# A change to a kernel

A Trainium2 kernel in raw Bass. Each change is traced through the code before it is run; then its result is given, and at the end why.

## The inputs

From the reference program:

~~~python
D_MODEL = 1024
BATCH = 1
SEQ = 512
DEPTH = 1
CHUNK = 64
LEFT_CHUNKS = 8
BAND = (LEFT_CHUNKS + 1) * CHUNK
Q_BLOCK = 128
MLA_HEADS = 8
MLA_Q_RANK = 256
MLA_KV_RANK = 128
MLA_NOPE = 64
MLA_ROPE = 32
MLA_QK = MLA_NOPE + MLA_ROPE
MLA_V = 64
ROPE_THETA = 10000.0
CA_HEADS = 8
CA_HEAD_DIM = 64
REL_CLIP = 128
D_MIX = MLA_HEADS * MLA_V + CA_HEADS * CA_HEAD_DIM
D_IN = MLA_Q_RANK + MLA_KV_RANK + MLA_ROPE + 3 * CA_HEADS * CA_HEAD_DIM
D_FF = 2816
CONV_WIDTH = 3
N_MOD = 6
EPS = 1e-6
NEG_INF = -1e30
PLE_DIM = 256
HEAD_DIM = 64
D_MIX_2 = D_MODEL
SB_HEADS = D_MIX_2 // 2 // HEAD_DIM
RET_HEADS = D_MIX_2 // 2 // HEAD_DIM
SB_WIDTH = SB_HEADS * HEAD_DIM
RET_WIDTH = RET_HEADS * HEAD_DIM
D_IN_2 = 3 * SB_WIDTH + 4 * RET_WIDTH
RET_CHUNK = 128
ROPE_BASE = 10000.0
N_EXPERTS = 32
TOP_K = 4
D_EXPERT = D_MODEL
SWIGLU_LIMIT = 7.0
SWIGLU_ALPHA = 1.702
MOE_BLOCK = 128
_drawn_inputs = setup_inputs
def setup_inputs(seed=0):
    out = dict(first_inputs(seed))
    for name, value in second_inputs(seed + 1).items():
        if name != "x":
            out[name + "_2"] = value
    return out
def setup_inputs(seed=0):
    import zlib
    import numpy as np
    out = dict(_drawn_inputs(seed))
    spreads = {}
    factors = {'g_q_latent': 5.261,
     'g_mla_q': 4.086,
     'g_mla_k': 5.913,
     'g_ca_q': 3.649,
     'g_ca_k': 4.397,
     'sb_q_gain_2': 4.136,
     'sb_k_gain_2': 4.453,
     'ret_q_gain_2': 3.098,
     'ret_k_gain_2': 3.193,
     'ret_gn_gain_2': 3.277,
     'ret_gn_bias_2': 8.282,
     'b_up_gate_2': 7.199,
     'b_down_2': 8.0,
     'g_ple_norm_2': 200.0,
     'b_router_2': 3.619}
    for name, (base, spread) in spreads.items():
        noise = np.random.default_rng([zlib.crc32(name.encode()), seed]).standard_normal(out[name].shape)
        drawn = base * np.exp(spread * noise) if base else spread * noise
        out[name] = __import__('jax').numpy.asarray(drawn.astype(out[name].dtype))
    for name, factor in factors.items():
        out[name] = (out[name] * factor).astype(out[name].dtype)
    return out
~~~

## The kernel

This version passes the check below. Parts that the changes do not touch are left out, as marked.

~~~python
import numpy as np
import concourse.bass as bass
from concourse import mybir
FP = mybir.dt.float32
BF = mybir.dt.bfloat16
FR = mybir.dt.float32r
I32 = mybir.dt.int32
U32 = mybir.dt.uint32
ALU = mybir.AluOpType
ACT = mybir.ActivationFunctionType
AX = mybir.AxisListType.X
P = 128
S = 512
NT = S // P
D = 1024
KT = D // P
# ... lines 17 to 26 left out
NE = 32
MAXSLOT = 50
TRASH = S
CW = 512
# ... lines 31 to 33 left out
HALVES = 2 * CHUNKS_E
SPLIT = list(range(HALVES))
# ... lines 36 to 41 stand in the diff
NV = VMK + 1
CWA = 2 * 2 * FB
VEC1, VEC2 = P, 256
VBA = VEC2 + 2 * FB
def constants():
    p = np.arange(P, dtype=np.float64)
    half1, half2 = ROPE // 2, HD // 2
    inv1 = 10000.0 ** (-np.arange(half1) / half1)
# ... lines 50 to 55 left out
    for par in range(2):
        for pair in range(H // 2):
            qdec[par * HD:(par + 1) * HD, pair] = np.exp(log_g[2 * pair + par] * (p + 1.0))[None]
            gch[par * HD:(par + 1) * HD, pair] = np.exp(log_g[2 * pair + par] * P)
    kdec = np.exp(log_g[None, :] * (P - 1 - p)[:, None])
    parts = [
        ("a", [("ident", np.eye(P)), ("inv1", np.tile(inv1, (P, 1))), ("inv2", np.tile(inv2, (P, 1)))]),
        ("b", [("strict", (p[None, :] < p[:, None]) * 1.0), ("negm", np.where(p[None, :] < p[:, None], 0.0, NEG)),
               ("dmat", dmat.reshape(P, -1)), ("qdec", qdec.reshape(P, -1)), ("kdec", kdec), ("gch", gch)]),
        ("c", [("tri", (p[:, None] <= p[None, :]) * 1.0), ("iota", np.tile(np.arange(S), (P, 1))),
# ... lines 66 to 72 stand in the diff
    for pack, entries in parts:
        start = at
# ... lines 75 to 79 left out
    return where, packs, np.concatenate(cols, axis=1).astype(np.float32)
def program(nc, g, out):
    where, packs, _ = constants()
    BASE = 16512
    KB = 1024
    names = [0]
    def at(off, shape, dt=FP, name=None):
        names[0] += 1
        return nc.alloc_sbuf_tensor_at(f"{name or 't'}_{names[0]}", shape, dt, offset=BASE + int(off))
# ... lines 89 to 95 left out
    C = [104 * KB]
    def take_C(shape, dt=FP, name=None):
        t = at(C[0], shape, dt, name)
        C[0] += -(-int(np.prod(shape[1:])) * 4 // 32) * 32
# ... lines 100 to 102 left out
    mod = take_C([P, 48], name="mod")
    stat = take_C([P, 96], name="stat")
    trig1 = take_C([P, NT, 2, ROPE // 2], name="trig1")
    trig2 = take_C([P, NT, 2, HD // 2], name="trig2")
    soft = take_C([P, 64], name="soft")
    hs = take_C([P, 416], name="hs")
    krope = take_C([P, NT, ROPE], name="krope")
    qtrig = take_C([P, NT, 4, ROPE // 2], name="qtrig")
    den = take_C([P, 8], name="den")
    cvec = take_C([P, 8], name="cvec")
    eps = take_C([P, 1], name="eps")
    one = take_C([P, 1], name="one")
    qs = take_C([P, 1], name="qs")
    assert C[0] <= 112 * KB, C[0]
    R = 112 * KB
# ... lines 118 to 205 left out
    junk3 = at(R + 32 * KB, [P, D], name="junk3")
# ... lines 207 to 215 stand in the diff
    stage_at = [16 * KB, 24 * KB, 48 * KB, 56 * KB, 0, 8 * KB, 32 * KB, 40 * KB, 64 * KB, 72 * KB, 80 * KB, 88 * KB]
    stage = [at(o, [P, HALF], name=f"stage{i}") for i, o in enumerate(stage_at)]
    w_lo = [at(o, [P, HALF], FR, name=f"w_lo{i}") for i, o in enumerate(stage_at)]
# ... lines 219 to 225 left out
    el = [at(R + (72 + 2 * i) * KB, [P, CW], name=f"el{i}") for i in range(2)]
# ... lines 227 to 233 stand in the diff
    def cc(n):
        return conc[:, where[n][0]:where[n][0] + where[n][1]]
    T = [96 * KB]
    def take_T(shape, dt=FP, name=None):
        t = at(T[0], shape, dt, name)
        T[0] += -(-int(np.prod(shape[1:])) * (2 if dt == BF else 4) // 32) * 32
        return t
    logits = take_T([P, NT, NE], name="logits")
# ... lines 242 to 252 left out
    slot_f = take_T([P, MAXSLOT], name="slot_f")
# ... lines 254 to 259 left out
    place_at = take_T([P, NT * 4], name="place_at")
    slot_of = take_T([P, NT * 4], name="slot_of")
    row_of = take_T([P, NT * 4], name="row_of")
    empty = take_T([P, MAXSLOT], name="empty")
    idx_tab = take_T([P, MAXSLOT], name="idx_tab")
    picked = take_T([P, 3], name="picked")
    gates = take_T([P, MAXSLOT], name="gates")
    idx_f = take_T([P, 4], name="idx_f")
# ... lines 268 to 276 stand in the diff
    assert T[0] <= 104 * KB, T[0]
    bank = [nc.alloc_psum_tensor(f"bank{i}", [P, 512], FP) for i in range(8)]
# ... lines 279 to 286 left out
    def cols(w, c0, n, k0=0, kn=None):
        kn = kn or w.shape[0] // P
# ... lines 289 to 318 left out
        for j, (k0, kn) in enumerate(DK):
# ... lines 320 to 327 left out
    ND = len(chunks)
# ... lines 329 to 339 left out
    before = [max((j for j in range(i) if place[j] == place[i]), default=None) for i in range(ND)]
# ... lines 341 to 493 left out
    FU, TK = list(told), list(uses)
# ... lines 495 to 508 left out
    sem = nc.alloc_semaphore
# ... lines 510 to 520 left out
    bank_taken = [sem(f"bank_taken{i}") for i in range(8)]
# ... lines 522 to 525 left out
        "constants_set", "bias_windows", "conv_taps", "stick_q_gain", "top_values", "gate_exp"))
    s_con, s_vrow, s_c, s_pos, s_rows1, s_ext, s_biasr = (sem(n) for n in (
# ... lines 528 to 536 stand in the diff
    s_ms, s_rt, s_nrm = sem("head_mean_square"), sem("head_rms"), sem("head_normed")
    s_max, s_P, s_pv = sem("row_max"), sem("probs"), sem("pv_done")
    s_msk = sem("stick_masked")
    s_o = sem("attention_out")
    s_conv, s_cg, s_act, s_xr = sem("conv_done"), sem("gate_silu"), sem("mlp_act"), sem("x_updated")
# ... lines 542 to 554 stand in the diff
    s_bdn = sem("down_bias_in")
    s_back = [sem(f"sum_back{t}") for t in range(NT)]
    s_last, s_lhot = sem("last_rows"), sem("last_hot")
    s_out = sem("final_rows")
    s_held = sem("held")
# ... lines 560 to 570 left out
    UP_BANKS = ((0, 1), (2, 3))
# ... lines 572 to 574 left out
    UP_SHAPE = (len(UP_BANKS), 2 * D // len(UP_BANKS))
# ... lines 576 to 587 left out
    def taken(eng, label):
        b, n, m = bank_of[label]
        eng.wait_ge((late_taken if label in late else bank_taken)[b], n)
    def take(ins, label):
        ins.then_inc((late_taken if label in late else bank_taken)[bank_of[label][0]], 1)
# ... lines 593 to 601 left out
        return bass.AP(tensor=ap1d.tensor, offset=ap1d.offset, ap=[[0, parts], [1, n]])
# ... lines 603 to 628 left out
    def top_before(i, h):
        n = SPLIT.index(h)
        if isinstance(i, int):
            left = [(j, k) for j in range(i + 1) for k in SPLIT if (k < 8 or j) and (j, k) < (i, h) and top_of(k) == top_of(h)]
            return left[-1] if left else None
        return (i, SPLIT[n - TOPS]) if n >= TOPS else (i - 1, SPLIT[max(m for m in range(len(SPLIT)) if m % TOPS == n)])
    def slot_at(i):
        return slice(i, i + 1) if isinstance(i, int) else bass.ds(i, 1)
    def n_slots(eng):
        return eng.value_load(nb_i[0:1, 0:1], min_val=NE, max_val=47)
    with nc.Block() as block:
        @block.sync
        def _(sp):
# ... lines 642 to 646 left out
            def vectors():
# ... lines 648 to 650 left out
                for name, r0 in (("g_ca_q", VCQ), ("g_ca_k", VCK), ("sb_q_gain_2", VSQ), ("sb_k_gain_2", VSK)):
                    for half in range(2):
                        sp.dma_start(vrow[0][r0:r0 + 1, half * HD:(half + 1) * HD], v[name]).then_inc(s_vrow, 16)
# ... lines 654 to 687 left out
            for n, c in enumerate((2, 5)):
                src = v["b_ada"][0, c * D:(c + 1) * D]
                sp.dma_start(gbias[:, n, :], row_bcast(src, D)).then_inc(s_gb, 16)
# ... lines 691 to 695 left out
            sp.dma_start(conb[:, :], v["consts"][:, packs["b"][0]:packs["b"][0] + packs["b"][1]]).then_inc(s_conb, 16)
# ... lines 697 to 699 left out
            sp.dma_start(ptok[:, :, :], v["p_2"][0, 0].rearrange("(t p) n -> p t n", p=P)).then_inc(s_ptok, 16)
            load(number[("ple",)])
            full(sp, ("S", 2, 4 * H - 1))
            sp.dma_start(gnrow[:, 0, :], row_bcast(v["ret_gn_gain_2"][0, :], CW)).then_inc(s_gn, 16)
            sp.dma_start(gnrow[:, 1, :], row_bcast(v["ret_gn_bias_2"][0, :], CW)).then_inc(s_gn, 16)
# ... lines 705 to 708 left out
            full(sp, ("oT", 3, NT - 1))
            sp.dma_start(grow_f[:, :], row_bcast(v["g_ffn_norm_2"][0, :], D)).then_inc(s_grf, 16)
# ... lines 711 to 717 stand in the diff
                    src = v["w_down_2"][0, bass.ds(e, 1), k0:k0 + 2 * P, :].rearrange("e (k p) n -> p (e k) n", p=P)
                else:
                    n, k = divmod(h, UP_HALVES)
                    kn, wide = UP_SHAPE
                    src = v["w_up_gate_2"][0, bass.ds(e, 1), k * kn * P:(k + 1) * kn * P, n * wide:(n + 1) * wide]
                    src = src.rearrange("e (k p) n -> p (e k) n", p=P)
                sp.dma_start(stage[h][:, :].rearrange("p (k n) -> p k n", k=src.shape[1]), src).then_inc(stage_in[h], 16)
            for h in range(8):
                if h == 0:
                    full(sp, ("ple", NT - 1, 1))
                elif h == 2:
                    full(sp, ("wout2", 0, NT - 1))
                elif h == 4:
                    full(sp, ("wout2", 1, NT - 1))
                expert(h, 0, False)
            sp.wait_ge(s_acc, 16 * NT)
            full(sp, ("router",))
            sp.wait_ge(s_hn, 16 * NT)
            sp.dma_start(bdn[:, :], v["b_down_2"][0]).then_inc(s_bdn, 16)
            sp.wait_ge(s_slots, 1)
            nb = n_slots(sp)
            with sp.Fori(1, nb) as i:
                e, d = slot_reg(sp, i), slot_reg(sp, i - 1)
                for h in range(HALVES):
                    if h == 8:
# ... lines 743 to 748 stand in the diff
                expert(h, d, True)
            for j in range(4):
                h = GATES_AT + j
                half_done(sp, nb - 1, h)
                src = cols(w["w_ple_gate_2"], j // 2 * CW, CW, j % 2 * (KT // 2), KT // 2)
                sp.dma_start(stage[h][:, :].rearrange("p (k n) -> p k n", k=KT // 2), src).then_inc(stage_in[h], 16)
            half_done(sp, nb - 1, 11)
# ... lines 756 to 762 left out
        def _(pool):
# ... lines 764 to 810 left out
            def gather():
                pool.indirect_dma_start(out=rows[:, :], out_offset=None, in_=hn_d[:, :],
                                        in_offset=bass.IndirectOffsetOnAxis(ap=idx_in[:, 0:1], axis=0),
                                        bounds_check=S - 1, oob_is_err=False).then_inc(s_got, 16)
            def scatter():
                pool.indirect_dma_start(out=acc_d[:, :], out_offset=bass.IndirectOffsetOnAxis(ap=idx_out[:, 0:1], axis=0),
# ... lines 817 to 819 left out
                pool.wait_ge(bank_full[7], k + FU[7])
# ... lines 821 to 830 stand in the diff
            pool.wait_ge(s_rows0, 1)
            pool.wait_ge(s_idx, 1)
            gather()
            pool.wait_ge(s_tab, 1)
            pool.wait_ge(s_got, 16)
# ... lines 836 to 838 left out
            pool.wait_ge(s_got, 32)
            index(idx_in, 2, 2)
            rows_turned(2)
# ... lines 842 to 853 stand in the diff
                scatter()
            pool.wait_ge(s_got, nb * 16 + 32)
            pool.wait_ge(s_scat, nb * 16)
            pool.wait_ge(bank_full[4], nb + (FU[4] - 1))
            pool.nop().then_inc(s_held, 1)
# ... lines 859 to 861 left out
        def _(act_e):
# ... lines 863 to 898 left out
            def hT_hi(nz, t):
                taken(act_e, ("xT", nz, t, 1))
                taken(act_e, ("xT", nz, t, 0))
                dst = (hT_top[0], hTs[0])[nz]
                fn(dst[:, :, t * P:(t + 1) * P], hT[:, :, t * P:(t + 1) * P], ACT.Copy).then_inc(s_thi, 1)
            def top(label, *hs_):
                for h in hs_:
# ... lines 906 to 908 left out
                    src, _, dst, kn, n = half_cols(label, h)
# ... lines 910 to 962 left out
            def out_T(kind, t):
                label = ("oT", kind, t)
                cols_t = slice(t * P, (t + 1) * P)
                b = full(act_e, label)
                if kind == 0:
                    take(fn(hT[:, 4:8, cols_t], blk3(b[:, :]), ACT.Copy), label)
                else:
# ... lines 970 to 975 stand in the diff
            copy_out(modrow[0][:, :], ("ada", 0))
            b = full(act_e, ("vecs",))
            fn(vec[:, 8:NV], b[:, 8:NV], ACT.Copy)
            fn(vec[:, VEC1:VEC1 + CWA], b[:, VEC1:VEC1 + CWA], ACT.Copy)
            take(fn(vec[:, VEC2:VEC2 + 2 * FB + 48], b[:, VEC2:VEC2 + 2 * FB + 48], ACT.Copy), ("vecs",))
# ... lines 981 to 984 left out
            for j, (a, dst) in enumerate(zip(ang, (trig1, trig2))):
                act_e.wait_ge(s_ang, j + 1)
                fn(dst[:, :, :, :], a[:, :, :, :], ACT.Sin).then_inc(s_trig, 1)
# ... lines 988 to 1043 left out
            def while_attending(s):
                if 8 <= s < 12:
                    cols_t = slice((s - 8) * P, (s - 7) * P)
                    fn(hT_top[1][:, 4:8, cols_t], hT[:, 4:8, cols_t], ACT.Copy).then_inc(s_ohi, 1)
# ... lines 1048 to 1053 left out
            def up_hi(c, gv):
# ... lines 1055 to 1061 left out
                fn(u_hi[gv][:, :, :], up_half(c, gv), ACT.Copy).then_inc(s_uhi, 1)
            up_hi(0, 0)
            up_hi(0, 1)
            def act_hi(k):
# ... lines 1066 to 1068 left out
                fn(act_top[k][:, :], act[:, k, :], ACT.Copy).then_inc(s_ahi, 1)
# ... lines 1070 to 1098 left out
            def raw_hi(t):
                for j in range(2):
                    b = full(act_e, ("xT", 2, t, j))
                    fn(hT_top[2][:, 4 * j:4 * j + 4, t * P:(t + 1) * P], blk3(b[:, :]), ACT.Copy).then_inc(s_rawhi, 1)
# ... lines 1103 to 1168 left out
            def tiles_T(dst, k):
                for j, b in enumerate((6, 7)):
                    act_e.wait_ge(bank_full[b], k + FU[b])
                    fn(dst[0][:, 4 * j:4 * j + 4, :], blk3(bank[b][:, :]), ACT.Copy).then_inc(s_xhi, 1)
            def split_hi(i, *hs_):
                for h in hs_:
                    src = half_in(act_e, i, h)
                    last = top_before(i, h)
# ... lines 1177 to 1182 stand in the diff
            def glu_line(i, j):
                act_e.wait_ge(bank_full[2 + j], FU[2 + j] + 1 + i)
                fn(el[j][:, :], bank[2 + j][:, :], ACT.Identity, bias=one[:, 0:1]).then_inc(bank_taken[2 + j], 1)
# ... lines 1186 to 1188 left out
            def output(i, n, scattered=None):
# ... lines 1190 to 1193 left out
                act_e.nop().then_inc(s_held, 1)
                fn(ey[:, n * CW:(n + 1) * CW], bank[4 + n][:, :], ACT.Copy,
                   scale=gates[:, bass.ds(i, 1)]).then_inc(bank_taken[4 + n], 1)
# ... lines 1197 to 1201 left out
            def columns3(t):
                label = ("xT", 3, t, 0)
                b = full(act_e, label)
                take(fn(hT[:, 0:4, t * P:(t + 1) * P], blk3(b[:, :]), ACT.Copy), label)
            def scaled3(t):
# ... lines 1207 to 1209 left out
                    act_e.wait_ge(s_zd, 16)
                    act_e.wait_ge(s_scat, 16)
# ... lines 1212 to 1218 stand in the diff
            columns3(0)
            square3(2)
# ... lines 1221 to 1231 left out
            split_hi(0, 4)
            tiles_T(xeT, 1)
            split_hi(0, 5)
            take(fn(gatesT[:, :], full(act_e, ("gT",))[0:NE, :], ACT.Copy), ("gT",))
            act_e.wait_ge(s_slots, 1)
            glu_gate(0, 0)
            glu_gate(0, 1)
# ... lines 1239 to 1256 stand in the diff
            fn(stat[:, 95:96], eps[:, 0:1], ACT.Sqrt)
            def last_rows(n):
                if n == 0:
                    act_e.wait_ge(s_tab, 1)
                act_e.wait_ge(bank_full[4 + n], nb + FU[4 + n])
                act_e.nop().then_inc(s_held, 1)
                fn(ea[:, n * CW:(n + 1) * CW], bank[4 + n][:, :], ACT.Copy, scale=gates[:, bass.ds(nb - 1, 1)]).then_inc(s_last, 1)
            def gate_top(j):
# ... lines 1265 to 1269 left out
                fn(gate_hi[j][:, :], src[:, :], ACT.Copy).then_inc(s_top, 1)
# ... lines 1271 to 1275 left out
            def columns(t):
# ... lines 1277 to 1283 left out
                fn(hT_top[3][:, 0:4, cols_t], hT[:, 0:4, cols_t], ACT.Copy).then_inc(s_thi, 1)
                taken(act_e, ("xT", 4, t, 1))
                fn(hT_top[3][:, 4:8, cols_t], hT[:, 4:8, cols_t], ACT.Copy).then_inc(s_thi, 1)
# ... lines 1287 to 1312 left out
        def _(pe):
            mm = nc.tensor.matmul
            def acquire(label):
                b, n, m = bank_of[label]
                if n > 1:
                    pe.wait_ge((late_taken if label in late else bank_taken)[b], n - 1)
# ... lines 1319 to 1344 left out
            def project(chunk_label, label, hi, lo, nz=None, then=None, within=None):
                for h in range(2):
                    pe.wait_ge(s_low, half_no[chunk_label, h] + 1)
                    _, wl, wh, kn, n = half_cols(chunk_label, h)
# ... lines 1349 to 1420 left out
            pe.nop().then_inc(s_done, len(COUNTED))
# ... lines 1422 to 1483 left out
            def half(a, h, c0, n):
# ... lines 1485 to 1512 left out
            for c in range(FB // 2):
                for gv in range(2):
                    pe.wait_ge(s_ulo, 2 * c + gv + 1)
                    for b2 in range(2):
                        b = acquire(("up", c, b2, gv))
                        for k in range(KT):
                            wh, wl = (a[gv][:, k, b2 * P:(b2 + 1) * P] for a in (u_hi, u_lo))
# ... lines 1520 to 1534 left out
            for n in range(2):
                for j, (k0, kn) in enumerate(DK):
                    for h in range(2):
                        pe.wait_ge(s_low, half_no[("down", n, j), h] + 1)
                        _, wl, wh, kh, _ = half_cols(("down", n, j), h)
# ... lines 1540 to 1580 left out
            def ret_out(n):
# ... lines 1582 to 1586 left out
                for pair in range(H // 2):
                    if n:
                        mm(b[:, pair * P:(pair + 1) * P], rqdT[:, pair, n * P:(n + 1) * P], state[n - 1][:, pair, :], start=True, stop=False,
                           skip_group_check=True)
                    for h in (2 * pair, 2 * pair + 1):
                        ins = mm(b[:, h * HD:(h + 1) * HD], rS[n % 2][:, h, :], rv[:, n, h * HD:(h + 1) * HD], start=n == 0, stop=True,
                                 skip_group_check=True)
                publish(ins, ("rO", n))
            pe.wait_ge(s_ptok, 16)
# ... lines 1596 to 1652 left out
            pe.wait_ge(s_route, 1)
# ... lines 1654 to 1657 left out
            def gates_T():
                pe.wait_ge(s_route, 2)
# ... lines 1660 to 1663 left out
            def turn(src, k):
                for j, b in enumerate((6, 7)):
                    pe.wait_ge(bank_taken[b], k + TK[b])
# ... lines 1667 to 1669 left out
            def fill(lhs, banks, i, h, k0, first, last):
                hi, lo = lhs
                n = CW * len(banks)
                wh, wl = (a[:, :].rearrange("p (k n) -> p k n", n=n) for a in (w_hi[top_of(h)], w_lo[h]))
                kn = KT // 2 * CW // n
                at_ = {b: CW * j for j, b in enumerate(sorted(banks))}
                pe.wait_ge(s_hi, split_no(i, h))
                if last:
                    pe.wait_ge(s_lo, split_no(i, h))
# ... lines 1679 to 1698 stand in the diff
                    n, k = divmod(h, UP_HALVES)
                    banks = UP_BANKS[n]
# ... lines 1701 to 1711 stand in the diff
                    pe.wait_ge(bank_taken[b], k + TK[b])
                for b in (4, 5):
                    pe.wait_ge(bank_taken[b], TK[b] + i)
                for j in range(4):
                    fill(eaT, (4, 5), at_, h0 + j, 2 * j, j == 0, j == 3)
            def turn_ea(i, k):
                for j in range(2):
                    pe.wait_ge(bank_taken[j], TK[j] + 1 + i)
                turn(ea, k)
            def slot_table():
# ... lines 1722 to 1727 left out
            pe.wait_ge(s_pick, 1)
# ... lines 1729 to 1732 left out
            pe.wait_ge(s_got, 16)
# ... lines 1734 to 1738 left out
            pe.wait_ge(s_got, 32)
            turn(rows, 1)
            pe.wait_ge(s_done, len(COUNTED) + len([h for h in COUNTED if h < 8]))
            pe.nop().then_inc(s_done, len([h for h in COUNTED if h >= 8]))
            pe.wait_ge(s_slots, 1)
            nb = n_slots(pe)
            with pe.Fori(1, nb) as i:
# ... lines 1746 to 1748 left out
                pe.wait_ge(s_got, 16 * i + 32)
                turn(rows, 2 * i + 1)
                down(i - 1, i, 8, 2 * i + 1)
            def down_bias(t, n):
                b = acquire(("add", t, n))
                mm(b[:, :], gatesT[:, t * P:(t + 1) * P], bdn[:, n * CW:(n + 1) * CW], start=True, stop=False)
            def add_last(t):
                for n in range(2):
# ... lines 1757 to 1762 stand in the diff
                down_bias(t, 0)
            pe.wait_ge(bank_taken[3], nb + TK[3])
            down_bias(1, 1)
            turn_ea(nb - 1, 2 * nb)
            down_bias(0, 1)
            down(nb - 1, nb, 0, 2 * nb + 1)
# ... lines 1769 to 1785 left out
            def gate(t):
                for n in range(2):
                    b = acquire(("gate", t, n))
                    for k in range(KT):
# ... lines 1790 to 1793 left out
                        wh, wl = (a[:, k % 4 * CW:(k % 4 + 1) * CW] for a in (gate_hi[j], w_lo[GATES_AT + j]))
# ... lines 1795 to 1805 left out
        def _(dve):
            link = Chain(dve, chain_v)
            ve = nc.vector
            dve.nop().then_inc(s_lo, BEHIND)
            tt, ts, stt = ve.tensor_tensor, ve.tensor_scalar, ve.scalar_tensor_tensor
            def norm(nz, columns=None, then=None):
# ... lines 1812 to 1819 left out
                for t in range(NT):
# ... lines 1821 to 1825 left out
                    ts(rows_of(nz)[t % 2][:, :], x[:, t, :], stat[:, 40 + k:41 + k], None, ALU.mult).then_inc(s_xn, 1)
# ... lines 1827 to 1837 left out
            def hT_lo(nz, t):
                cols_t = slice(t * P, (t + 1) * P)
                hi, lo = ((hT_top[0], hT_low), (hTs[0], hTs[1]))[nz]
                dve.wait_ge(s_thi, nz * NT + t + 1)
                tt(lo[:, :, cols_t], hT[:, :, cols_t], hi[:, :, cols_t].bitcast(FP), ALU.subtract).then_inc(s_tlo, 1)
            def low(label, *hs_):
                for h in hs_:
                    dve.wait_ge(s_top, half_no[label, h] + 1)
                    src, dst, hi, kn, n = half_cols(label, h)
# ... lines 1847 to 1853 left out
            def out_low(kind, t):
                cols_t = slice(t * P, (t + 1) * P)
                dve.wait_ge(s_ohi, 4 * kind + t + 1)
                if kind == 0:
                    tt(hT_low[:, 4:8, cols_t], hT[:, 4:8, cols_t], hT_top[1][:, 4:8, cols_t].bitcast(FP), ALU.subtract).then_inc(s_olo, 1)
                    return
                label = ("oT", kind, t)
                k0 = {1: 0, 2: 0, 3: 4}[kind]
                hi = hT_top[1][:, 0:4, cols_t] if kind == 1 else out_top[kind - 2][:, :, cols_t]
# ... lines 1863 to 1896 left out
            def attention(kind, PR, PT, o, also=None):
                for s in range(4 * H + OT_LAG[kind] + 1):
                    if s < 4 * H:
# ... lines 1900 to 1902 left out
                        if kind == 0:
# ... lines 1904 to 1907 left out
                            lo = max(t - 1, 0) * P
# ... lines 1909 to 1913 left out
                        elif kind == 1:
# ... lines 1915 to 1917 left out
                            ts(c, c, hs[:, 3 * 32 + s:3 * 32 + s + 1], None, ALU.mult).then_inc(s_max, 1)
# ... lines 1919 to 2163 left out
            def act_lo(k):
                dve.wait_ge(s_ahi, k + 1)
                tt(act_low[:, k, :], act[:, k, :], act_top[k][:, :].bitcast(FP), ALU.subtract).then_inc(s_alo, 1)
            for i in range(FB + 1):
# ... lines 2168 to 2171 left out
                if i < FB:
# ... lines 2173 to 2186 left out
                    dve.nop().then_inc(s_taps, 1)
# ... lines 2188 to 2200 left out
            def raw_lo(t):
# ... lines 2202 to 2209 left out
                dve.nop().then_inc(s_tlo, 1)
# ... lines 2211 to 2217 left out
            dve.nop().then_inc(s_xn, NT)
# ... lines 2219 to 2222 left out
            dve.wait_ge(s_conb, 16)
# ... lines 2224 to 2294 left out
            def ret_var(n):
# ... lines 2296 to 2298 left out
                ts(st, st, 1.0 / HD, EPS, ALU.mult, ALU.add).then_inc(s_ms, 1)
# ... lines 2300 to 2318 left out
            dve.wait_ge(s_gn, 32)
            dve.wait_ge(s_sg, 1)
            ret_gate(0)
            for n in range(NT):
# ... lines 2323 to 2332 left out
                if n:
# ... lines 2334 to 2352 stand in the diff
                b = full(dve, label)
# ... lines 2354 to 2357 left out
                if n:
                    dve.nop().then_inc(s_xr, 1)
# ... lines 2360 to 2362 left out
            def split_lo(i, *hs_):
                for h in hs_:
                    dve.wait_ge(s_hi, split_no(i, h))
                    tt(w_lo[h][:, :], stage[h][:, :], w_hi[top_of(h)][:, :].bitcast(FP), ALU.subtract).then_inc(s_lo, 1)
            dve.wait_ge(s_conc, 16)
            ve.tensor_copy(found3[:, :, 0], cc("tok_high"))
# ... lines 2369 to 2375 stand in the diff
            dve.wait_ge(s_grf, 16)
# ... lines 2377 to 2406 left out
            dve.nop().then_inc(s_lT, 1)
# ... lines 2408 to 2416 left out
            tt(gate4[:, :, :], top8[:, :, 0:4], top8[:, :, 0:1].broadcast_to([P, NT, 4]), ALU.subtract).then_inc(s_top8, 1)
# ... lines 2418 to 2422 left out
            ve.tensor_reduce(chosen[:, :, :], eq4[:, :, :, :].rearrange("p t k e -> p t e k"), AX, ALU.max).then_inc(s_route, 1)
            def rest_T(dst, n):
                for j, b in enumerate((6, 7)):
                    dve.wait_ge(s_xhi, n + j + 1)
                    k = slice(4 * j, 4 * j + 4)
                    tt(dst[1][:, k, :], blk3(bank[b][:, :]), dst[0][:, k, :].bitcast(FP), ALU.subtract).then_inc(bank_taken[b], 1)
# ... lines 2429 to 2431 left out
            tt(pick[:, :, :], bc(cc("iota")[:, 0:P], 1, [P, NT, P]), rank[:, :, 0:1].broadcast_to([P, NT, P]), ALU.is_equal).then_inc(s_pick, 1)
# ... lines 2433 to 2437 left out
            stt(idx_f[:, 0:1], picked[:, 2:3], cc("no_trash"), picked[:, 1:2], ALU.mult, ALU.add).then_inc(s_empty, 1)
            dve.wait_ge(s_empty, 1)
            ts(idx_f[:, 1:2], idx_f[:, 0:1], picked[:, 0:1], cc("trash"), ALU.add, ALU.add).then_inc(s_row, 1)
            dve.wait_ge(s_row, 1)
            ve.tensor_copy(idx_in[:, :], idx_f[:, 1:2]).then_inc(s_idx, 1)
# ... lines 2443 to 2469 left out
            ve.tensor_copy(nb_i[:, :], ends[:, NE - 1:NE]).then_inc(s_slots, 1)
# ... lines 2471 to 2477 left out
            ve.tensor_reduce(gate_of[:, :, :], gate_eq[:, :, :, :].rearrange("p t k e -> p t e k"), AX, ALU.add).then_inc(s_route, 1)
            tt(row_hot[:, :, :], bc(cc("iota")[:, 0:P], 1, [P, NT * 4, P]), bc(row_of[:, :], 2, [P, NT * 4, P]),
               ALU.is_equal).then_inc(s_tabin, 1)
            def read_table():
# ... lines 2482 to 2487 left out
                dve.nop().then_inc(s_tab, 1)
            def glu(i, j):
                e_ = ea[:, j * CW:(j + 1) * CW]
                dve.wait_ge(bank_taken[2 + j], TK[2 + j] + 1 + i)
                ts(el[j][:, :], el[j][:, :], -6.0, 8.0, ALU.max, ALU.min).then_inc(s_lin, 1)
                dve.wait_ge(s_lin, 4 * i + (2 * j + 1))
# ... lines 2494 to 2501 stand in the diff
            split_lo(0, 6, 7)
# ... lines 2503 to 2509 stand in the diff
                split_lo(i, 4, 5)
                rest_T(eaT, 4 * i)
                split_lo(i, 6, 7, 8, 9, 10, 11)
# ... lines 2513 to 2522 stand in the diff
                tt(w_lo[GATES_AT + j][:, :], stage[GATES_AT + j][:, :], gate_hi[j][:, :].bitcast(FP), ALU.subtract).then_inc(s_low, 1)
            def add(t):
# ... lines 2525 to 2531 left out
                dve.nop().then_inc(s_xr, 1)
            def scaled(t):
# ... lines 2534 to 2538 left out
                ts(xn_late[t % 2][:, :], x[:, t, :], stat[:, 40 + k:41 + k], None, ALU.mult).then_inc(s_xn, 1)
            def columns(t):
# ... lines 2541 to 2546 left out
                for j in range(2):
                    dve.wait_ge(s_thi, 2 * NT + 2 * t + j + 1)
                    ks = slice(4 * j, 4 * j + 4)
                    tt(hT_low[:, ks, cols_t], hT[:, ks, cols_t], hT_top[3][:, ks, cols_t].bitcast(FP), ALU.subtract).then_inc(s_tlo, 1)
            def finish(t, n):
# ... lines 2552 to 2554 left out
                cs = slice(n * CW, (n + 1) * CW)
# ... lines 2556 to 2599 left out
~~~

## The check

Each version is built for the chip and then run in the instruction-level simulator with its race detector on. The run must end, and the outputs must be finite and agree with the reference within bounds. A version can fail by a data race, a semaphore race, a deadlock, NaN or inf, wrong values, a read of memory that it has not written, or a refusal by the build. The simulator fills memory that was never written with NaN and refuses most reads of bytes that still belong to an earlier tile.

## Change 1, to the kernel above

~~~diff
--- before.py
+++ after.py
@@ -36,6 +36,7 @@
 TOPS = 6
 GATES_AT = 4
 BEHIND = len([h for h in SPLIT if h >= 8])
+PRE = 8
 S_MAX = 0.9999933123588562
 VC, VGA, VGM, VG2, VGF, VGP, VQL, VKL, VCQ, VCK, VSQ, VSK, VCB = 0, 8, 16, 24, 32, 40, 48, 50, 51, 52, 53, 54, 55
 VMQ, VMK = VCB + 2 * FB, VCB + 2 * FB + 1
@@ -66,7 +67,7 @@
                ("slots", np.tile(np.arange(MAXSLOT), (P, 1))), ("tok_low", p[:, None] + P * (np.arange(NT) % 2)[None, :]),
                ("tok_high", np.tile(2 * P * (np.arange(NT) // 2), (P, 1))),
                ("trash", TRASH + p[:, None]), ("no_trash", -(TRASH + p[:, None])), ("trash_next", TRASH + 1 + p[:, None]),
-               ("tok_next", p[:, None] + 1 + P * np.arange(NT)[None, :]), ("pmod", np.tile((p % 32)[:, None], (1, P)))]),
+               ("tok_next", p[:, None] + 1 + P * np.arange(NT)[None, :])]),
     ]
     where, cols, packs = {}, [], {}
     at = 0
@@ -207,9 +208,6 @@
     xn3 = [at(R + o * KB, [P, D], name=f"xn3_{i}") for i, o in enumerate((70, 74, 60, 64))]
     grow_f = at(R + 56 * KB, [P, D], name="grow_f")
     pp = at(R + 32 * KB, [P, NT, D], name="pp")
-    bsum = at(R, [NE, 2 * D], name="bsum")
-    brem = at(R + 12 * KB, [NE, 2 * D], name="brem")
-    btmp = at(R + 66 * KB, [NE, D], name="btmp")
     tmpx = at(R + 54 * KB, [P, CW], name="tmpx")
     zero = at(R + 62 * KB, [P, D], name="zero")
     HALF = CHUNK // 2
@@ -227,7 +225,8 @@
     pick = at(R + 80 * KB, [P, NT, P], BF, name="pick")
     found3 = at(R + 81 * KB, [P, NT, 3], BF, name="found3")
     last_hot = at(R + 80 * KB, [P, S], name="last_hot")
-    bias3 = at(R + 82 * KB, [3 * NE, 2 * D], BF, name="bias3")
+    bias_raw = at(R + 82 * KB, [P, CW], name="bias_raw")
+    bias_all = [at(R + o * KB, [P, CW], name=f"bias_all{i}") for i, o in enumerate((84, 80))]
     bdn = at(R + 68 * KB, [NE, D], name="bdn")
     gatesT = at(R + 86 * KB, [NE, S], name="gatesT")
     conc = at(R + 88 * KB, [P, packs["c"][1]], name="conc")
@@ -268,9 +267,9 @@
     idx_all = take_T([P, MAXSLOT], I32, name="idx_all")
     idx_in = take_T([P, 1], I32, name="idx_in")
     idx_out = take_T([P, 1], I32, name="idx_out")
-    hot = take_T([3 * NE, P], BF, name="hot")
     nb_i = take_T([P, 1], I32, name="nb_i")
     ones = take_T([P, P], BF, name="ones")
+    one_row = take_T([P, P], name="one_row")
     tri = take_T([P, P], BF, name="tri")
     cntp = take_T([P, NE], name="cntp")
     brt = take_T([P, NE], name="brt")
@@ -528,9 +527,9 @@
         "consts_in", "vectors_in", "c_in", "positions_in", "gain_rows_in", "bias_ext_in", "bias_windows_in"))
     s_x = [sem(f"x_in{t}") for t in range(NT)]
     s_part = sem("modulation_part")
-    s_gb, s_conb, s_gn, s_grf, s_wrt, s_ptok, s_conc, s_bsum = (sem(n) for n in (
+    s_gb, s_conb, s_gn, s_grf, s_wrt, s_ptok, s_conc, s_raw = (sem(n) for n in (
         "gate_bias_in", "consts_b_in", "group_norm_rows_in", "ffn_gain_row_in", "router_in", "p_in",
-        "consts_c_in", "expert_bias_in"))
+        "consts_c_in", "up_bias_in"))
     s_kz = sem("ca_keys_zeroed")
     s_ang, s_trig, s_srep = sem("angles"), sem("trig"), sem("silu_c_rep")
     s_mod, s_sq, s_xn = sem("modulation"), sem("x_rms"), sem("x_normed")
@@ -542,13 +541,15 @@
     s_rqd, s_kd, s_rsq, s_sg = sem("rqd"), sem("k_decayed"), sem("ret_squares"), sem("ret_gate")
     s_zero, s_zd, s_acc = sem("zeros"), sem("zeros_out"), sem("moe_sum_init")
     s_hn = sem("hn_rows_out")
-    s_route, s_slots, s_b3 = sem("choices_gates_parts"), sem("slot_table"), sem("expert_bias_split")
-    s_pick, s_idx, s_got, s_hotu = (sem(n) for n in (
-        "pick_built", "gather_index", "rows_gathered", "hot_up"))
+    s_route, s_slots = sem("choices_gates_parts"), sem("slot_table")
+    s_bc, s_pre = sem("bias_broadcast"), sem("bias_in_bank")
+    s_pick, s_idx, s_got = (sem(n) for n in (
+        "pick_built", "gather_index", "rows_gathered"))
     s_scat = sem("scattered")
     s_wg = sem("router_gained")
     s_rawhi, s_rms2 = sem("raw_columns_hi"), sem("mix_rows_rms")
     s_lT, s_rms3, s_xr3 = sem("logits_in_columns"), sem("rows_rms"), sem("rows_scaled")
+    s_one = sem("row_of_ones")
     s_next, s_rows0 = sem("pool_indices"), sem("rows_cleared")
     s_tabin, s_tab = sem("table_operands"), sem("table_ready")
     s_tri = sem("triangle_and_ones")
@@ -711,7 +712,10 @@
             sp.dma_start(wrt[:, :, :], w["w_router_2"].rearrange("(k p) n -> p k n", p=P)).then_inc(s_wrt, 16)
             sp.dma_start(brt[:, :], row_bcast(v["b_router_2"][0, :], NE)).then_inc(s_wrt, 16)
             sp.dma_start(conc[:, :], v["consts"][:, packs["c"][0]:packs["c"][0] + packs["c"][1]]).then_inc(s_conc, 16)
-            sp.dma_start(bsum[:, :], v["b_up_gate_2"][0]).then_inc(s_bsum, 16)
+            def up_bias(e):
+                src = v["b_up_gate_2"][0, e, :].rearrange("e (j n) -> (e j) n", n=CW)
+                sp.dma_start(bias_raw[0:P:NE, :], src).then_inc(s_raw, 16)
+            up_bias(slice(0, 1))
             def expert(h, e, down):
                 if down:
                     k0 = h % 4 * 2 * P
@@ -743,6 +747,11 @@
                         full(sp, ("table",))
                     half_done(sp, i - 1, h)
                     expert(h, e if h < 8 else d, h >= 8)
+                    if h == 3:
+                        sp.wait_ge(s_bc, 4 * i)
+                        up_bias(bass.ds(e, 1))
+            sp.wait_ge(s_bc, 4 * nb)
+            up_bias(slice(NE - 1, NE))
             d = slot_reg(sp, nb - 1)
             for h in range(4):
                 half_done(sp, nb - 1, h)
@@ -821,10 +830,16 @@
             def index(dst, s, n):
                 nc.gpsimd.tensor_copy(dst[:, :], idx_all[:, slot_at(s)]).then_inc(s_next, 1)
                 pool.wait_ge(s_next, n)
+            def bias_rows(i, b):
+                pool.wait_ge(s_raw, 16 * i + 16)
+                pool.wait_ge(s_pre, PRE + 4 * i + (b - 5))
+                pool.nop().then_inc(s_held, 1)
+                nc.gpsimd.partition_broadcast(bias_all[b % 2][:, :], bias_raw[b * NE:b * NE + 1, :]).then_inc(s_bc, 1)
             def output_stands(i):
                 pool.wait_ge(bank_taken[4], TK[4] + 1 + i)
                 pool.wait_ge(bank_taken[5], TK[5] + 1 + i)
                 pool.nop().then_inc(s_held, 1)
+            pool.nop().then_inc(s_bc, 4)
             for t in range(NT):
                 full(pool, ("wout2", 1, t))
             nc.gpsimd.memset(rows[:, :], 0.0).then_inc(s_rows0, 1)
@@ -842,12 +857,18 @@
             gather()
             pool.wait_ge(s_slots, 1)
             nb = n_slots(pool)
+            bias_rows(1, 0)
+            bias_rows(1, 1)
             with pool.Fori(1, nb) as i:
+                bias_rows(i, 2)
+                bias_rows(i, 3)
                 pool.wait_ge(s_got, 16 * i + 32)
                 index(idx_in, i + 2, 2 * i + 1)
                 rows_turned(2 * i + 2)
                 pool.nop().then_inc(s_held, 1)
                 gather()
+                bias_rows(i + 1, 0)
+                bias_rows(i + 1, 1)
                 pool.wait_ge(s_scat, 16 * i)
                 index(idx_out, i - 1, 2 * i + 2)
                 output_stands(i - 1)
@@ -970,6 +991,7 @@
                     dst = hT_top[1][:, 0:4, cols_t] if kind == 1 else out_top[kind - 2][:, :, cols_t]
                     fn(dst, blk3(b[:, :]), ACT.Copy).then_inc(s_ohi, 1)
             act_e.nop().then_inc(s_hi, BEHIND)
+            act_e.nop().then_inc(s_pre, PRE)
             act_e.wait_ge(s_mset, 2)
             b = full(act_e, ("cT",))
             take(fn(cvec[:, :], b[:, 0:8], ACT.Silu), ("cT",))
@@ -1177,6 +1199,11 @@
                     if last is not None:
                         half_done(act_e, *last)
                     fn(w_hi[top_of(h)][:, :], src[:, :], ACT.Copy).then_inc(s_hi, 1)
+            def bias_in(i, *banks):
+                for b in banks:
+                    act_e.wait_ge(bank_taken[b], TK[b] + i)
+                    act_e.wait_ge(s_bc, 4 * i + b + 1)
+                    fn(bank[b][:, :], bias_all[b % 2][:, :], ACT.Copy).then_inc(s_pre, 1)
             def glu_gate(i, j):
                 act_e.wait_ge(bank_full[j], FU[j] + 1 + i)
                 fn(ea[:, j * CW:(j + 1) * CW], bank[j][:, :], ACT.Sigmoid, scale=1.702)
@@ -1212,7 +1239,7 @@
                 fn(xn3[t][:, :], x[:, t, :], ACT.Copy, scale=stat[:, k:k + 1]).then_inc(s_xr3, 1)
             act_e.wait_ge(s_conc, 16)
             fn(tri[:, :], cc("tri"), ACT.Copy).then_inc(s_tri, 1)
-            act_e.wait_ge(s_b3, 1)
+            taken(act_e, ("oT", 3, NT - 1))
             split_hi(0, 0, 1, 2)
             square3(0)
             square3(1)
@@ -1239,18 +1266,23 @@
             split_hi(0, 6, 7)
             glu_parts(0)
             tiles_T(xeT, 2)
-            split_hi(1, 0, 1, 2, 3)
+            split_hi(1, 0, 1)
+            bias_in(1, 0, 1)
+            split_hi(1, 2, 3)
             nb = n_slots(act_e)
             with act_e.Fori(1, nb) as i:
                 split_hi(i, 4, 5)
                 tiles_T(eaT, 2 * i + 1)
+                bias_in(i, 2, 3)
                 split_hi(i, 6, 7, 8, 9)
                 glu_gate(i, 0)
                 glu_gate(i, 1)
                 split_hi(i, 10, 11)
                 glu_parts(i)
                 tiles_T(xeT, 2 * i + 2)
-                split_hi(i + 1, 0, 1, 2, 3)
+                split_hi(i + 1, 0, 1)
+                bias_in(i + 1, 0, 1)
+                split_hi(i + 1, 2, 3)
                 output(i - 1, 0, 16 * i)
                 output(i - 1, 1)
             tiles_T(eaT, 2 * nb + 1)
@@ -1679,20 +1711,20 @@
                     for b in banks:
                         for k in range(kn):
                             cs = slice(at_[b], at_[b] + CW)
-                            mm(bank[b][:, :], hi[:, k0 + k, :], wh[:, k, cs], start=False, stop=False)
-                            mm(bank[b][:, :], lo[:, k0 + k, :], wh[:, k, cs], start=False, stop=False)
-                            ins = mm(bank[b][:, :], hi[:, k0 + k, :], wl[:, k, cs], start=False, stop=k == kn - 1)
+                            mm(bank[b][:, :], hi[:, k0 + k, :], wh[:, k, cs], start=False, stop=False, skip_group_check=banks[0] < 4 and not isinstance(i, int))
+                            mm(bank[b][:, :], lo[:, k0 + k, :], wh[:, k, cs], start=False, stop=False, skip_group_check=banks[0] < 4 and not isinstance(i, int))
+                            ins = mm(bank[b][:, :], hi[:, k0 + k, :], wl[:, k, cs], start=False, stop=k == kn - 1, skip_group_check=banks[0] < 4 and not isinstance(i, int))
                         ins.then_inc(bank_full[b], 1)
                     return
                 for k in range(kn):
                     for b in banks:
-                        mm(bank[b][:, :], hi[:, k0 + k, :], wh[:, k, at_[b]:at_[b] + CW], start=first and k == 0, stop=False)
+                        mm(bank[b][:, :], hi[:, k0 + k, :], wh[:, k, at_[b]:at_[b] + CW], start=first and k == 0, stop=False, skip_group_check=banks[0] < 4 and not isinstance(i, int))
                     for b in banks:
-                        mm(bank[b][:, :], lo[:, k0 + k, :], wh[:, k, at_[b]:at_[b] + CW], start=False, stop=False)
+                        mm(bank[b][:, :], lo[:, k0 + k, :], wh[:, k, at_[b]:at_[b] + CW], start=False, stop=False, skip_group_check=banks[0] < 4 and not isinstance(i, int))
                 pe.wait_ge(s_lo, split_no(i, h))
                 for k in range(kn):
                     for b in banks:
-                        ins = mm(bank[b][:, :], hi[:, k0 + k, :], wl[:, k, at_[b]:at_[b] + CW], start=False, stop=False)
+                        ins = mm(bank[b][:, :], hi[:, k0 + k, :], wl[:, k, at_[b]:at_[b] + CW], start=False, stop=False, skip_group_check=banks[0] < 4 and not isinstance(i, int))
                 ins.then_inc(s_done, 1)
             def up(i, *hs_):
                 for h in hs_:
@@ -1701,11 +1733,16 @@
                     if h == 0:
                         for b in (6, 7):
                             pe.wait_ge(bank_taken[b], TK[b] + 1 if isinstance(i, int) else 2 * i + TK[b])
-                        pe.wait_ge(s_hotu, i + 1)
-                    if k == 0:
+                    if h == 0 and isinstance(i, int):
+                        pe.wait_ge(s_raw, 16)
+                        pe.wait_ge(s_one, 1)
+                        for b in range(4):
+                            pe.wait_ge(bank_taken[b], TK[b])
+                            mm(bank[b][:, :], one_row[b * NE:b * NE + 1, :], bias_raw[b * NE:b * NE + 1, :], start=True, stop=False)
+                    elif k == 0:
                         for b in banks:
-                            pe.wait_ge(bank_taken[b], TK[b] + i)
-                            mm(bank[b][:, :], hot[:, :], bias3[:, b * CW:(b + 1) * CW], start=True, stop=False)
+                            if not isinstance(i, int):
+                                pe.wait_ge(s_pre, PRE + 4 * i + (b - 3))
                     fill(xeT, banks, i, h, k * len(UP_BANKS), False, k == UP_HALVES - 1)
             def down(i, at_, h0, k):
                 for b in (6, 7):
@@ -1757,6 +1794,7 @@
                     b = bank[bank_of[("add", t, n)][0]]
                     publish(mm(b[:, :], last_hot[:, t * P:(t + 1) * P], ea[:, n * CW:(n + 1) * CW], start=False, stop=True), ("add", t, n))
             pe.wait_ge(s_bdn, 16)
+            pe.wait_ge(s_pre, 4 * nb + (PRE - 2))
             taken(pe, ("gT",))
             for t in range(2):
                 pe.wait_ge(bank_taken[2 * t], nb + TK[2 * t])
@@ -2334,19 +2372,6 @@
                     out_low(3, n - 1)
             out_low(3, NT - 1)
             ve.memset(zero[:, :], 0.0).then_inc(s_zero, 1)
-            dve.wait_ge(s_bsum, 16)
-            for c in range(2):
-                part_ = slice(c * D, (c + 1) * D)
-                for k in range(3):
-                    b3 = bias3[k * NE:(k + 1) * NE, part_]
-                    if k:
-                        left, before = (bsum, btmp) if k == 1 else (brem, bsum)
-                        back3 = before[:, :] if k == 1 else before[:, part_]
-                        link(ve.tensor_tensor(brem[:, part_], left[:, part_], back3, ALU.subtract))
-                    link(ve.tensor_copy(b3, (brem if k else bsum)[:, part_]))
-                    if k < 2:
-                        link(ve.tensor_copy(bsum[:, part_] if k else btmp[:, :], b3))
-            dve.nop().then_inc(s_b3, 1)
             low(("wout2", 1), 0)
             def residual2(n, t):
                 label = ("wout2", n, t)
@@ -2369,7 +2394,7 @@
             ve.tensor_copy(found3[:, :, 1], cc("tok_low"))
             ve.memset(found3[:, :, 2], 1.0)
             ve.memset(ones[:, :], 1.0)
-            ts(hot[:, :], cc("pmod")[0:3 * NE, :], 0.0, None, ALU.is_equal).then_inc(s_hotu, 1)
+            ve.memset(one_row[:, :], 1.0).then_inc(s_one, 1)
             dve.wait_ge(s_wrt, 32)
             tt(wrt[:, :, :], wrt[:, :, :], bc(vec[:, VGF:VGF + KT], 2, [P, KT, NE]), ALU.mult).then_inc(s_wg, 1)
             split_lo(0, 0, 1, 2)
@@ -2494,8 +2519,6 @@
                 stt(el[j][:, :], e_, S_MAX, el[j][:, :], ALU.min, ALU.mult).then_inc(s_lin, 1)
                 dve.wait_ge(s_lin, 4 * i + (2 * j + 2))
                 stt(e_, bank[j][:, :], 7.0, el[j][:, :], ALU.min, ALU.mult).then_inc(bank_taken[j], 1)
-            def hot_row(dst, s_, s):
-                ts(dst[:, :], cc("pmod")[0:3 * NE, :], slot_f[0:3 * NE, slot_at(s_)], None, ALU.is_equal).then_inc(s, 1)
             dve.wait_ge(s_slots, 1)
             split_lo(0, 4, 5)
             read_table()
@@ -2503,7 +2526,6 @@
             glu(0, 0)
             glu(0, 1)
             rest_T(xeT, 2)
-            hot_row(hot, 1, s_hotu)
             split_lo(1, 0, 1, 2, 3)
             nb = n_slots(dve)
             with dve.Fori(1, nb) as i:
@@ -2513,10 +2535,10 @@
                 glu(i, 0)
                 glu(i, 1)
                 rest_T(xeT, 4 * i + 2)
-                hot_row(hot, i + 1, s_hotu)
                 split_lo(i + 1, 0, 1, 2, 3)
             rest_T(eaT, 4 * nb)
             link(ve.tensor_copy(idx_f[:, 2:3], idx_all[:, bass.ds(nb - 1, 1)]))
+            dve.wait_ge(s_pre, 4 * nb + (PRE - 2))
             ts(last_hot[:, :], cc("iota"), idx_f[:, 2:3], None, ALU.is_equal).then_inc(s_lhot, 1)
             def gate_low(j):
                 dve.wait_ge(s_top, len(half_no) + j + 1)
~~~

### Trace

1. The hunks in order.
- `PRE = 8` is added. The `pmod` constant leaves pack c.
- `bsum`, `brem`, `btmp` and `bias3` go. `bias_raw` takes R+82..84 KB, and `bias_all` takes R+84..86 (even banks) and R+80..82 (odd banks).
- `hot` (256 B) is replaced by `one_row` (512 B).
- Semaphores `s_raw`, `s_bc`, `s_pre`, `s_one` are added. `s_bsum`, `s_b3`, `s_hotu` go.
- Sync: `up_bias` runs before the experts, at h == 3 of each trip, and once after the loop.
- Pool: `bias_rows` and a nop of 4 on `s_bc`.
- Scalar: a nop of 8 on `s_pre`, `bias_in` into banks 0..3, and the wait on `s_b3` becomes `taken(("oT", 3, NT - 1))`.
- Tensor: slot 0 gets four K=1 bias products, later slots accumulate onto Scalar's data, and a `s_pre` wait is added in the tail.
- Vector: the three-way bias split and `hot_row` go; `one_row` is set; a `s_pre` wait stands before `last_hot`.

2. Shapes of the load. `v["b_up_gate_2"][0, e, :]` is [1, 2048]. Splitting by n=512 gives [4, 512], and e has size 1, so merging e with j is one stride of 512. The destination `bias_raw[0:P:NE, :]` names partitions 0, 32, 64, 96. Does the partition step matter? The Trainium skill (DMA: Bandwidth & Descriptors) warns about partition steps in dims other than the leading one; here the step is in dim 0. Row j is the bias of bank j, since up half h = 4n+k uses banks `UP_BANKS[n]`, with columns n*1024 onward.

3. `s_raw` counts. The first load gives 16. Trip i raises it to 16i+16. The load after the loop raises it to 16nb+16. Pool waits `16 * i + 16` for slot i: 32 for i=1, and 16nb+16 for i=nb, which the final load supplies. Can two loads share the semaphore in flight? Trip i waits `s_bc` 4i, and for i > 1 that count follows Pool's wait for 16i. For i=1, `half_done(sp, 0, 3)` follows Tensor's `wait_ge(s_raw, 16)`. Neither overlaps.

4. `s_bc` counts. The nop gives 4; row b of slot i leaves 4+4(i-1)+b+1 = 4i+b+1, exactly Scalar's wait. Sync's 4i before overwriting with slot i means slot i-1 row 3: 4(i-1)+4 = 4i. At i=1 the wait 4 is met by the nop alone. What protects slot 0's rows from the overwrite? All four bias products are issued at h == 0, ahead of half 3, and `half_done(sp, 0, 3)` precedes the load; matmuls complete in program order per the skill's TensorE page. That closes it.

5. `s_pre` counts. The nop gives 8; `bias_in(i, b)` leaves 8+4(i-1)+b+1 = PRE+4i+b-3. Tensor waits PRE+4i+(b-3), equal. Pool waits PRE+4i+(b-5), the copy of b-2, the last reader of the same `bias_all[b % 2]`. For slot 1: 7 and 8 are met by the nop; 9 and 10 by the copies of banks 0 and 1. For slot 2 row 0: 11, the copy of bank 2 of slot 1. Right for a middle trip as well.

6. Banks before Scalar's write. Vector's `glu(i, j)` and Scalar's `glu_line` bring `bank_taken` to TK+1+i. `bias_in(i+1, 0, 1)` waits TK+i+1, and `bias_in(i, 2, 3)` waits TK+i, both after slot i or i-1 is read. Tensor no longer waits `bank_taken` itself, but `s_pre` follows it. No two engines meet in one bank.

7. Accumulating onto Scalar's data. The PSUM page warns that ScalarE writes neither set nor clear `has_written`, so a nonzero seed survives only where the bits are set. Who sets them? Slot 0's `mm(..., start=True, stop=False)` writes all 128 partitions and 512 columns of banks 0..3. Inside the loop the printed products into those banks are `start=False`; turns use banks 6 and 7, down uses 4 and 5. The bits stay set, so every trip adds. The flags also name `skip_group_check` for these dynamic slots, and slot 0 opens its groups itself.

8. Slot 0 operands. `one_row` and `bias_raw` are both FP32 with K=1 at partitions 0, 32, 64, 96, which are legal row tile starts. Each product has its own bank. `s_one` and `s_raw` 16 cover both operands. The hoisting makes h == 0 wait `TK[b]` for banks 2 and 3 too. If a label between halves 0 and 4 used bank 2 or 3, this would hang or mix data. The bank assignment and Tensor lines 1734 to 1738 are left out, so this remains an unseen risk.

9. Memory under `bias_all[1]`: `pick` (80..81) and `found3` (from 81). Pool's first odd broadcast comes after its `s_tab` and `s_idx` waits. `s_idx` follows Vector's use of `picked`, hence the product of `pick` and `found3`; `s_tab` follows the table read. Both tenants are dead. `last_hot` reuses 80..82: Vector waits 4nb+PRE-2 = PRE+4nb+1-3, the copy of slot nb bank 1, the last reader.

10. Early write of `bias_raw`. The old `bias3` covered 82..86 and was written before the `wout2` residuals, so the operands of `wout2` cannot lie there. The new DMA is ordered after `full(("oT", 3, NT - 1))`, when the last gated rows have already been turned. The remaining earlier tenants are in lines left out.

11. Does the cross-engine loop close? Pool in trip i, before its scatter, needs Sync's load of slot i+1. That needs `half_done(i, 0..3)` and Sync's own trip i, whose h 8..11 wait only for Tensor's trip i-1. Tensor's up(i, 0) needs `bias_in(i, 0, 1)`, supplied by Pool's trip i-1. `bias_in(i, 2, 3)` needs Pool's rows at the top of trip i, after scatter(i-2), whose output Scalar made at the end of trip i-1. Scalar's `output(i - 1, 0, 16 * i)` needs scatter(i-2), already behind. No cycle among these.

12. One more order: `bias_in(i, 2, 3)` follows `tiles_T(eaT, 2 * i + 1)`, which needs `turn_ea(i-1, 2i)`. This is safe if Tensor turns before half 4. Lines 1746 to 1748 are left out; Scalar and Vector split only 4 and 5 before consuming `eaT`, which is consistent with a turn between halves 3 and 4.

13. Tail. Scalar's last trip writes banks 0 and 1 for slot nb, where nothing accumulates. Tensor waits `4 * nb + (PRE - 2)` before `down_bias`, whose `start=True` overwrites. Sync's last load stands before the loads of the final down halves, and its wait 4nb is met at the top of Pool's last trip.

14. Removed waits. `s_b3` followed `out_low(3, NT - 1)`; `taken(("oT", 3, NT - 1))` waits for that same read. `bsum`, `brem`, `btmp` no longer exist, so nothing else there needs order. `hot`'s waits went with `hot`. Slot 0 is always expert 0, as the old `hot` for 0 also assumed. `one_row` adds 256 B; the total under `T[0] <= 104 * KB` cannot be formed.

15. `partition_broadcast` takes one SBUF row at partitions 0, 32, 64, 96 and writes SBUF only, so no PSUM rule is touched. The Trainium skill does not say more about its source partition. `bias_in` writes PSUM as fp32, which is legal.

16. Weighing: no printed line yields a fault. The riskiest access is the accumulation onto Scalar-written banks, closed by slot 0's full-bank `start=True` products. The residual risks are the unseen bank labels of step 8, the unseen turn position of step 12, and the broadcast's operand rules. The forecast is a pass.

Verdict before the run: it passes the check (chance of passing: 72 in 100).

### Result

The version failed with a data race.

~~~text
RaceCondition: Serialization hazard (Pool instruction with Q7 core 2 reading SBUF partitions 32-47 then Pool instruction with Q7 core 0 reading SBUF partitions 32-47): the earlier instruction completes at semaphore $228 >= 48 and engine Pool has only waited for $228 >= 32 when the current instruction issues; two Q7 cores both reading, or both writing, the same 16 SBUF partitions at the same time can corrupt data and hang the Pool engine (seen on trn2 hardware). Make the Pool engine wait for the earlier instruction's completion before it issues the current one.
Earlier instruction:
I-828 :  PL DMACopy out=[dt.float32@rows_217_265_set:[[1024, 128], [1, 1024]]] in=[dt.float32@hn_rows_set:[[1024, 640], [1, 1024]], dt.int32@idx_in_263_311_set:[[1, 128], [1, 1]], R[Pool_val_511_826]] queue=qPoolDynamic mode=Copy oob_is_err=False cce_op=AluOpType.bypass single_packet=False ant_dge_precooked=False  update:S[rows_gathered]+=16
Current instruction:
I-846 :  PL PartitionBroadcast out=[dt.float32@bias_all1_231_279_set:[[512, 128], [1, 512]]] in=[dt.float32@bias_raw_229_277_set+16384:[[512, 1], [1, 512]]] isa_opcode=240 verify=True op_name=PartitionBroadcast _channels=128  update:S[bias_broadcast]++1
~~~

## Trying a fix

The message sets the third `gather()` (`$228 >= 48`, earlier instruction; core 2 reads `idx_in` on partitions 32-47) against the new broadcast of `bias_rows(1, 1)` (core 0 reads `bias_raw` at 16384 = 32 * 512, partition 32). Pool has waited only for 32. Added calls after `gather()` set it off. Slot i's rows need `s_got` at 16 * i + 32: 48 for slot 1, and 16 * i + 48 for slot i + 1. The same slip stands at the trip top after `scatter()`, which needs `s_scat` 16 * i, and in reverse: `index` reads all partitions right after a broadcast, with no wait on `s_bc`. Waiting inside `bias_rows`, before and after the broadcast, covers every call; row b finishes at 4 * i + b + 1.

~~~diff
--- before.py
+++ after.py
@@ -832,8 +832,10 @@
                 pool.wait_ge(s_next, n)
             def bias_rows(i, b):
+                pool.wait_ge(s_got, 16 * i + 32)
                 pool.wait_ge(s_raw, 16 * i + 16)
                 pool.wait_ge(s_pre, PRE + 4 * i + (b - 5))
                 pool.nop().then_inc(s_held, 1)
                 nc.gpsimd.partition_broadcast(bias_all[b % 2][:, :], bias_raw[b * NE:b * NE + 1, :]).then_inc(s_bc, 1)
+                pool.wait_ge(s_bc, 4 * i + b + 1)
             def output_stands(i):
                 pool.wait_ge(bank_taken[4], TK[4] + 1 + i)
@@ -861,4 +863,5 @@
             bias_rows(1, 1)
             with pool.Fori(1, nb) as i:
+                pool.wait_ge(s_scat, 16 * i)
                 bias_rows(i, 2)
                 bias_rows(i, 3)
~~~

Every broadcast now follows the completed gather and scatter before it, and every later Pool instruction follows the broadcast. The waits name work Pool has already issued, so they should close no cycle. The `s_scat` count is the one the same trip already waits for; its first 16 likely comes before the loop, since Scalar's `scaled3` waits for it too. No space changes. The remaining risk is a second fault behind the first, in the bank seeding or left-out lines. Chance of passing: 66 in 100.

The patched version passed the check.

The run confirms that the fault is gone, in the simulator only, as the patched version was not run on a chip. The order is real but exceeds the need: row 0 starts at partition 0, so slot rows do not all "need `s_got`", and its overlap with the gather is lost. "Covers every call" is too wide: the scatter is met by the wait at the trip top. No hunk was tested alone; the first 16 of `s_scat` was a guess.

## Why change 1 failed

The deciding rule is the message's: two Q7 cores must not read, or write, the same 16 partitions at once, and cores are counted from an operand's start. Before the change, Pool's printed compute operands all started at partition 0, so among them each 16 partitions always met the same core. The waits on `s_raw` and `s_pre` say nothing about the gather's completion. The hazard is real on trn2, so a chip run could be corrupted or hang.

The trace in hindsight. Step 15 stopped too early: "takes one SBUF row at partitions 0, 32, 64, 96 and writes SBUF only" is true, but the step closed on PSUM legality and never asked which Q7 core reads that row, nor which earlier Pool instruction was still running. The Trainium skill's GPSIMD Engine Reference does warn that "Consecutive Pool instructions are not a barrier between Q7 cores"; its stated case is a read of freshly written partitions, while the read-read case comes from the message.

The printed code showed `gather()` followed by `bias_rows(1, 1)` with no further `s_got` wait. Step 11 ordered Pool's work only for deadlock. Step 16's "no printed line yields a fault" is therefore false, and its residual risks name the broadcast's operand rules but not the outstanding gather.

The counts in steps 3 to 5 recount correctly. The patched version supports the accumulation argument of step 7 in the simulator only.

To carry over. When a Pool compute instruction is added with an operand that starts above partition 0, map its Q7 cores from that start and check every Pool instruction, gathers and scatters included, whose completion Pool has not yet waited for, even when both only read or both only write. This hazard needs two different cores on the same 16 partitions; where both instructions give those partitions to the same core, it asks for no wait. Check the later Pool instructions against the new one in the same way.
